# A change to a kernel

A Trainium2 kernel in raw Bass. Each change is traced through the code before it is run; then its result is given, and at the end why.

## The inputs

From the reference program:

~~~python
D_MODEL = 1024
BATCH = 1
SEQ = 1024
DEPTH = 1
DEC_BATCH = 8
DEC_SEQ = 1
PAST_LEN = 1024
PAGE_SIZE = 128
HEAD_DIM = 64
H_A = 8
KV_A = 2
G_A = H_A // KV_A
H_B = 8
WINDOW_A = 128
DILATIONS = ((128, 1), (512, 4), (2048, 16))
WINDOW_B = 2048
BLOCK = 128
BAND = 128
ROT_DIM = HEAD_DIM // 4
ROPE_THETA = 500000.0
Q_A = H_A * HEAD_DIM
K_A = KV_A * HEAD_DIM
Q_B = H_B * HEAD_DIM
D_MIX = Q_A + Q_B
D_IN = Q_A + 2 * K_A + 3 * Q_B
SPLITS = (Q_A, Q_A + K_A, Q_A + 2 * K_A, Q_A + 2 * K_A + Q_B, Q_A + 2 * K_A + 2 * Q_B)
PEER_HEADS = 8
PEER_QDIM = 256
N_KEYS = 128
N_EXPERTS = N_KEYS * N_KEYS
PEER_TOPK = 16
PEER_CHUNK = 128
EPS = 1e-6
kernel_name = 'hymba_swa_sink_dilated_peer_step'
_drawn_inputs = setup_inputs
def setup_inputs(seed: int = 0) -> dict:
    key = jax.random.key(seed)
    ks = jax.random.split(key, 17)
    nrm = lambda k, shape, scale: scale * jax.random.normal(k, shape, jnp.float32)
    w_a_buf = min(WINDOW_A, PAST_LEN)
    w_b_buf = min(WINDOW_B, PAST_LEN)
    return {
        'x_prompt': nrm(ks[0], (BATCH, SEQ, D_MODEL), 1.0),
        'x_sample': nrm(ks[1], (DEC_BATCH, DEC_SEQ, D_MODEL), 1.0),
        'cache_swa_kv': nrm(ks[2], (DEPTH, DEC_BATCH, w_a_buf, 2, KV_A, HEAD_DIM), 1.0),
        'cache_dil_kv': nrm(ks[3], (DEPTH, DEC_BATCH, w_b_buf, 2, H_B, HEAD_DIM), 1.0),
        'attn_norm': 1.0 + nrm(ks[4], (DEPTH, D_MODEL), 0.02),
        'w_in': nrm(ks[5], (DEPTH, D_MODEL, D_IN), D_MODEL ** -0.5),
        'sinks': nrm(ks[6], (DEPTH, H_A), 0.5),
        'out_norm_a': 1.0 + nrm(ks[7], (DEPTH, Q_A), 0.02),
        'out_norm_b': 1.0 + nrm(ks[8], (DEPTH, Q_B), 0.02),
        'w_out': nrm(ks[9], (DEPTH, D_MIX, D_MODEL), D_MIX ** -0.5),
        'ffn_norm': 1.0 + nrm(ks[10], (DEPTH, D_MODEL), 0.02),
        'peer_w_q': nrm(ks[11], (DEPTH, D_MODEL, PEER_HEADS * PEER_QDIM), D_MODEL ** -0.5),
        'peer_sub_keys': nrm(ks[12], (DEPTH, PEER_HEADS, 2, N_KEYS, PEER_QDIM // 2), (PEER_QDIM // 2) ** -0.5),
        'peer_u': nrm(ks[13], (DEPTH, N_EXPERTS, D_MODEL), D_MODEL ** -0.5),
        'peer_v': nrm(ks[14], (DEPTH, N_EXPERTS, D_MODEL), PEER_HEADS ** -0.5),
        'final_norm': 1.0 + nrm(ks[15], (D_MODEL,), 0.02),
    }
def setup_inputs(seed=0):
    import zlib
    import numpy as np
    out = dict(_drawn_inputs(seed))
    spreads = {}
    factors = {'sinks': 6.324,
     'out_norm_a': 10.429,
     'out_norm_b': 10.375,
     'ffn_norm': 10.481,
     'final_norm': 8.112}
    for name, (base, spread) in spreads.items():
        noise = np.random.default_rng([zlib.crc32(name.encode()), seed]).standard_normal(out[name].shape)
        drawn = base * np.exp(spread * noise) if base else spread * noise
        out[name] = jnp.asarray(drawn.astype(out[name].dtype))
    for name, factor in factors.items():
        out[name] = (out[name] * factor).astype(out[name].dtype)
    return out
~~~

## The kernel

This version passes the check below. Parts that the changes do not touch are left out, as marked.

~~~python
from contextlib import ExitStack
import concourse.bass as bass
from concourse import mybir
F32 = mybir.dt.float32
U32 = mybir.dt.uint32
I32 = mybir.dt.int32
ALU = mybir.AluOpType
ACT = mybir.ActivationFunctionType
AX_X = mybir.AxisListType.X
P = 128
D = 1024
NT = 8
NS = 8
KD = D // P
HD = 64
D_IN = 2304
HEADS = 8
# ... lines 18 to 23 left out
QA, KVA, QB, KB, VB_, END = 0, 512, 768, 1280, 1792, 2304
COLS = {"kva": (KVA, 256), "kb": (KB, 512), "vb": (VB_, 512), "qa": (QA, 512), "qb": (QB, 512)}
CHUNKS = ("kva", "kb", "vb", "qa", "qb")
SAMPLE = NT
GROUPS = ((0,), (1, 2), (3, 4), (5, 6), (7, SAMPLE))
ORDER = tuple(t for g in GROUPS for t in g)
OI = {t: i for i, t in enumerate(ORDER)}
RU, RV = 6, 7
ROWS = 3
NEAR = 3
LAG = 18
WIDE = 264
SC_SLOTS = 4
SLOTS = 4
SLOT = {t: (i - 1) % SLOTS for t, i in OI.items()}
# ... lines 39 to 52 stand in the diff
W_AT = {x: (b, i) for b in range(4) for i, x in enumerate(W_LOADS[b])}
# ... lines 54 to 56 left out
    return sum(rows_of(t) for t in group)
def prompt_of(group):
    return tuple(t for t in group if t != SAMPLE)
def projection_stages(g):
    out, later = [], []
    def ripe(now):
        for item in [x for x in later if x[0] <= now]:
            out.append(item[1])
            later.remove(item)
    now = 0
    for t in GROUPS[g]:
        out += [("xq", t, 0), ("xg", t, 0)]
    for c, half in PARTS:
        if c == CHUNKS[0] and half:
            out += [("xm", g, 0), ("xr", g, 0)]
        for t in GROUPS[g]:
            out.append(("z", (c, half), t))
            now += 1
            ripe(now)
            if half:
                later.append((now + 1, ("ze", c, t)))
                if c != "vb" and t != SAMPLE:
                    later += [(now + 2, ("zt", c, t)), (now + 3, ("zv", c, t))]
    ripe(now + 1)
    ripe(now + 2)
    ripe(now + 3)
    return out
def attention_stages(t):
    blocks = t + 1
    out = []
    if t == 0:
        for a in range(HEADS + 1):
            if a < HEADS:
                out += [("s", t, a, 0, 0.8, 0.0), ("sm", t, a, 0, 0.0, 2.0), ("se", t, a, 0, 0.0, 0.0)]
            if a:
                out += [("p", t, a - 1, 0, 1.4, 0.0), ("pe", t, a - 1, 0, 0.0, 0.0), ("v", t, a - 1, 0, 1.1, 0.0),
                        ("vd", t, a - 1, 0, 0.0, 0.6), ("vo", t, a - 1, 0, 0.0, 0.0)]
    else:
        for a in range(HEADS):
            out += [("s", t, a, 0, 0.5 + 0.22 * blocks, 0.0), ("sm", t, a, 1, 0.0, 1.2 + 0.14 * blocks),
                    ("se", t, a, 0, 0.0, 0.0), ("p", t, a, 1 if t < 4 else 2, 0.8 + 0.4 * blocks, 0.0),
                    ("pe", t, a, 1, 0.0, 0.0), ("v", t, a, 1, 0.6 + 0.28 * blocks, 0.0), ("vd", t, a, 0, 0.0, 0.6),
                    ("vo", t, a, 1, 0.0, 0.0)]
    return out + norm_stages(t)
# ... lines 101 to 112 left out
def output_stages(g):
    first = [[("o", t, 0, 0, 7.0, 0.0), ("o", t, 1, 0, 7.0, 0.0)] for t in GROUPS[g]]
    out = list(first[0])
    for i, t in enumerate(GROUPS[g]):
        after = first[i + 1] if i + 1 < len(first) else [None, None]
        out += [("ox", t, 0, 2, 0.0, 1.3), after[0], ("os", t, 0, 1, 0.0, 0.0), ("on", t, 0, 1, 0.0, 3.0), after[1],
                ("oh", t, 0, 0, 0.0, 1.4), ("ht", t, 0, 1, 3.2, 0.0), ("hv", t, 0, 1, 0.0, 0.0)]
    return [s for s in out if s]
def ranking_stages(g):
    group = GROUPS[g]
    wide = 3.3 if len(group) == 1 else 3.9
    keys = 0.4 * len(group)
    def scores(h):
        out = []
        for i in (2 * h, 2 * h + 1):
            out += [("q", g, i, 0, wide, 0.0), ("qe", g, i, 1, 0.0, 0.0), ("k", g, i, 1, keys, 0.0),
                    ("ke", g, i, 1, 0.0, 0.0)]
        return out
    def ranks(h):
        out = []
        tiles = prompt_of(group)
        for t in tiles:
            out += [("r0", g, h, 0, 0.0, 3.3, t), ("r1", g, h, 0, 0.0, 2.2, t)]
        out += [("r2", g, h, 0, 0.0, 1.9, tiles), ("r3", g, h, 0, 0.0, 2.0, tiles)]
        return out + [("ge", g, h, 0, 0.0, 0.0), ("gd", g, h, 1, 0.0, 0.9)]
    out = scores(0)
    for h in range(HEADS):
        one, other = ranks(h), scores(h + 1) if h + 1 < HEADS else []
        while one or other:
            if len(one) >= len(other):
                out.append(one.pop(0))
            else:
# ... lines 145 to 157 stand in the diff
def pick_u(p):
# ... lines 159 to 168 left out
    last = pick_u(p - 1) if p else None
# ... lines 170 to 184 left out
    kind, a, b = s[:3]
    sample = SAMPLE in (a, b) if kind in ("ze", "z") else a == SAMPLE
    n = a + 1 if kind in ("s", "sm", "se", "p", "pe", "v") else 0
    first = n == 1
# ... lines 189 to 217 left out
def merged(queues):
    queues = [list(q) for q in queues]
    spread = (1.0, SPREAD)
    def work(q):
        return sum(time for s in q for _, time in times_of(s))
    total = [work(q) for q in queues]
    out = []
    while any(queues):
        i = max((i for i, q in enumerate(queues) if q), key=lambda i: -(1.0 - work(queues[i]) / total[i]) * spread[i])
# ... lines 227 to 250 stand in the diff
    if kind == "s":
        return (last("zv") + last("ze") if b == 0 else []) + items("sm", two) + items("vo", two) + last("ox")
    if kind == "sm":
        return at("s", a, b) + items("p", two) + (last("z") + last("nt") + last("ht") if b == 0 else [])
    if kind == "se":
        return at("sm", a, b)
    if kind == "p":
        return at("se", a, b) + items("pe", two) + (last("zv") + last("hv") + last("ng") if b == 0 else [])
    if kind == "pe":
        return at("p", a, b) + items("v", two) + (last("z") if b == 0 else [])
    if kind == "v":
        return at("pe", a, b) + items("vo", two)
# ... lines 263 to 268 left out
    if kind == "qe":
        return at("q", a, b) + last("k")
# ... lines 271 to 277 stand in the diff
        return last("r1")
# ... lines 279 to 285 stand in the diff
        "sin": last("v") + last("oh") + last("n3"), "ssc": last("smul") + last("sm"), "ssm": last("ssc"), "sse": last("ssm"),
# ... lines 287 to 289 left out
def weights_of(n):
# ... lines 291 to 297 left out
    else:
# ... lines 299 to 317 stand in the diff
    def __init__(self):
        self.on_pe = {}
        self.order = {e: [] for e in ENGINES}
# ... lines 321 to 327 stand in the diff
        self.part_end, self.begins = {}, {}
# ... lines 329 to 338 left out
        self.ends = {}
# ... lines 340 to 414 left out
        ready = 0.0
# ... lines 416 to 422 left out
        if BASE[n][0] in ("smul", "spv") and BASE[n][2] == 0:
# ... lines 424 to 500 left out
        for kind, q, time in self.picks[e][self.pick[e]:self.pick[e] + 40]:
# ... lines 502 to 507 left out
        for n, i, time in self.parts[e][self.base[e]:self.base[e] + 12]:
# ... lines 509 to 511 left out
    def send(self):
# ... lines 513 to 515 left out
        ready = self.pool
        if k == "u":
# ... lines 518 to 520 left out
            key = (n, len(times_of(BASE[n])) - 1)
            if key not in self.part_end:
# ... lines 523 to 529 stand in the diff
            ready = max(ready, done + HOP)
# ... lines 531 to 587 left out
        for kind, p, _ in self.picks["DVE"][self.pick["DVE"]:]:
# ... lines 589 to 593 left out
        for kind, x in self.order[e]:
# ... lines 595 to 601 left out
        at = [(self.part_end[n, len(times_of(s)) - 1], 0, n, ("stage", s)) for n, s in enumerate(BASE)]
# ... lines 603 to 611 left out
Z_ITEMS = [(s[1][0], s[2]) for s in BASE if s[0] == "z" and s[1][1]]
Z_PARTS = {s[1:3]: i + 1 for i, s in enumerate(s for s in BASE if s[0] == "z")}
ZI = {x: i for i, x in enumerate(Z_ITEMS)}
ZBUF = {x: i for i, x in enumerate(x for x in Z_ITEMS if x[0] != "vb" or x[1] == SAMPLE)}
ROPED = {x: i for i, x in enumerate(x for x in Z_ITEMS if x[0] != "vb")}
ZT = {x: i for i, x in enumerate(x for x in Z_ITEMS if x[0] != "vb" and x[1] != SAMPLE)}
# ... lines 618 to 635 left out
PE_PLACES = [p for p in range(PLACES) if ON_PE.get(p)]
PE_ORD = {p: i for i, p in enumerate(PE_PLACES)}
# ... lines 638 to 646 left out
def build(nc, x_all, xT_all, cache_swa, cache_dil, w_in, sinks, w_out, w_q, keys, peer_u, peer_v, ident, gain_cols,
          ffn_gain, final_gain, rope_cs, mask_b, mask_a, mask_sb, mask_sa, iota16, eye8, eye_tok, head_mask, h_rows,
          y_p, y_s, swa_p, dil_p, swa_s, dil_s):
    with ExitStack() as ctx:
        def sb(name, shape, dt=F32):
# ... lines 652 to 654 left out
        def sem(name):
            return ctx.enter_context(nc.semaphore(name))
        def need(eng, s, n):
            if n > 0:
                eng.wait_ge(s, n)
        def scratch(name, shape):
            return nc.dram_tensor(name, shape, F32, kind="Internal").ap()
# ... lines 662 to 667 left out
        KTB = sb("KTB", [P, 4, D])
        VB = sb("VB", [P, NT, 512])
        kTA = sb("kTA", [P, NEAR, P])
        vA = sb("vA", [P, NEAR, P])
        u_ring = sb("u_ring", [P, RU, D])
        v_ring = sb("v_ring", [P, RV, D])
        wbuf = sb("wbuf", [P, 4, 2048])
        T = sb("T", [P, 2, KD * WIDE])
        qT = sb("qT", [P, 2, KD, P])
        S = sb("S", [P, D + 256])
        PT = sb("PT", [P, 10, P])
        o_all = sb("o_all", [P, D])
        accs = sb("accs", [P, ROWS, D])
        hb = sb("hb", [P, ROWS, D])
# ... lines 682 to 692 left out
        idn = sb("idn", [P, P])
# ... lines 694 to 700 left out
        ss = sb("ss", [P, NT + 1])
# ... lines 702 to 737 left out
        wz = sb("wz", [P, NS, 8])
# ... lines 739 to 749 stand in the diff
        xT = {t: x.rearrange("p (k n) -> p k n", k=KD) for t, x in xT_flat.items()}
        hT = [T[:, g % 2, 0:KD * width_of(group)].rearrange("p (k n) -> p k n", k=KD)
# ... lines 752 to 763 stand in the diff
        s_q = rest[:, 1024:2048]
# ... lines 765 to 786 left out
        acc = pb("acc", [P, D])
        pS = pb("pS", [P, D])
        pT = pb("pT", [P, D])
        pM = pb("pM", [P, 512])
        pA = pb("pA", [P, 512])
        c_in = sem("c_in")
        c2_in = sem("c2_in")
# ... lines 794 to 799 stand in the diff
        x2_out = sem("x2_out")
# ... lines 801 to 812 left out
        x_mm = sem("x_mm")
        x_g = sem("x_g")
        z_mm = sem("z_mm")
        z_ev = sem("z_ev")
        z_rope = sem("z_rope")
        zt_mm = sem("zt_mm")
        zt_ev = sem("zt_ev")
        a_s = sem("a_s")
        a_max = sem("a_max")
        a_exp = sem("a_exp")
        a_t = sem("a_t")
        a_te = sem("a_te")
        a_pv = sem("a_pv")
        a_rd = sem("a_rd")
        a_o = sem("a_o")
# ... lines 828 to 830 left out
        n_t = sem("n_t")
        n_T = sem("n_T")
# ... lines 833 to 837 left out
        h_T = sem("h_T")
# ... lines 839 to 880 left out
        Z_UPTO = [sum(len(CHUNKS) * len(GROUPS[i]) for i in range(g + 1)) for g in range(len(GROUPS))]
        ZT_UPTO = [sum(4 * sum(t != SAMPLE for t in GROUPS[i]) for i in range(g + 1))
                   for g in range(len(GROUPS))]
        def stores_of(slot, x):
            return sum(ZBUF[y] % 2 == slot and (y[1] == SAMPLE or y[0] == "kb" or y == ("kva", NT - 1))
                       for y in Z_ITEMS[:ZI[x] + 1] if y in ZBUF)
# ... lines 887 to 898 stand in the diff
                        sp.wait_ge(q_mm, 16 * wg + 2 * (wpart + 1))
# ... lines 900 to 909 stand in the diff
                else:
                    sp.dma_start(wbuf[:, b, :], w_q[:, 2048 * part:2048 * (part + 1)]).then_inc(wt_in[b], 16)
            next_load = {}
            for b in range(4):
                for i in range(len(W_LOADS[b]) - 1):
                    at = user_of(W_LOADS[b][i])
                    kind, g, part = W_LOADS[b][i + 1]
                    if kind == "out" and g == LAST and part[0] == 0:
                        at = ("sfo", 0, 0)
                    next_load.setdefault(at, []).append((b, i + 1))
            def load_xT(t):
# ... lines 921 to 926 stand in the diff
                sp.dma_start(s_x, x_all[NT * P:NT * P + NS, :]).then_inc(sx2_in, 16)
            def cache_copy(r):
                n = 1023 * D
                src = cache_dil[r:r + 1].rearrange("r s n -> r (s n)")[:, D:D + n]
                dst = dil_s[r:r + 1].rearrange("r s n -> r (s n)")[:, 0:n]
                sp.dma_start(dst.rearrange("r (a b) -> (r a) b", a=176),
                             src.rearrange("r (a b) -> (r a) b", a=176)).then_inc(cache_out, 16)
            def store_z(c, t):
                rows = slice(t * P, (t + 1) * P)
                if t == SAMPLE:
                    c0, w = COLS[c]
                    slot = ZBUF[c, t] % 2
                    if c == "vb":
# ... lines 940 to 958 stand in the diff
                for slot in range(2):
# ... lines 960 to 1018 left out
            def sample_masks():
                for dst, src in ((s_mB, mask_sb), (s_mA, mask_sa), (s_hm, head_mask)):
                    sp.dma_start(dst, src).then_inc(smask_in, 16)
            def sample_values(r):
# ... lines 1023 to 1026 left out
                for dst, src in cache_rows(s_v, r, 1):
                    sp.dma_start(dst, src).then_inc(sv_in, 16)
# ... lines 1029 to 1049 stand in the diff
                if what == "stage":
# ... lines 1051 to 1109 left out
        def _(pool):
# ... lines 1111 to 1127 left out
            def rows_at(pick):
                if pick[0] == "s":
# ... lines 1130 to 1137 stand in the diff
                        pool.wait_ge(h_out, 16)
# ... lines 1139 to 1147 left out
        def _(pe):
            seen = {"ze": 0, "zv": 0, "ox": 0, "hv": 0, "ng": 0, "ke": 0, "sm": 0, "pe": 0, "vo": 0}
# ... lines 1150 to 1159 stand in the diff
                if half == 0:
                    if c == CHUNKS[0]:
# ... lines 1162 to 1178 stand in the diff
                i = ZT[c, t]
# ... lines 1180 to 1193 stand in the diff
                rows = slice(64 * par, 64 * par + 64)
                if a == 0:
                    pe.wait_ge(z_ev, seen["ze"])
                    pe.wait_ge(zt_ev, seen["zv"])
                    need(pe, o_x2, seen["ox"])
                if t == 0:
# ... lines 1200 to 1202 left out
                    pe.matmul(pS[:, base + 256:base + 384], qT[rows, 0, p, :], kTA[rows, 0, :],
                              start=True, stop=True).then_inc(a_s, 1)
# ... lines 1205 to 1220 stand in the diff
                A, par = 8 * t + a, a % 2
                pe.wait_ge(a_exp, A + 1)
                if a == 0:
                    need(pe, zt_ev, seen["zv"])
                    need(pe, h_T, seen["hv"])
                    need(pe, n_T, seen["ng"])
                if t == 0:
                    need(pe, a_te, A - 1)
                    pe.transpose(pT[:, 512 * par:512 * par + P], S[:, 640 * par:640 * par + P], idn[:, :])
                    pe.transpose(pT[:, 512 * par + P:512 * par + 2 * P], S[:, 640 * par + 256:640 * par + 384],
                                 idn[:, :]).then_inc(a_t, 1)
                    return
# ... lines 1233 to 1237 left out
                m.then_inc(a_t, 1)
            def values(t, a):
                A, p, par = 8 * t + a, a // 2, a % 2
                cols = slice(p * P + par * HD, p * P + par * HD + HD)
# ... lines 1242 to 1248 stand in the diff
                    return
# ... lines 1250 to 1254 left out
                m.then_inc(a_pv, 1)
# ... lines 1256 to 1283 left out
            def queries(g, i):
                n = 16 * g + i
                b, j = W_AT["q", g, i // 2]
                if i % 2 == 0:
# ... lines 1288 to 1294 stand in the diff
                                  hT[g][:, k, :], start=(k == 0), stop=(k == KD - 1))
# ... lines 1296 to 1340 left out
            def weigh(p):
                v = pick_v(p)
                t, entry = tile_of(v), V_ENTRY[p]
# ... lines 1344 to 1349 stand in the diff
                    w, R = wz[:, v[1], :], NS
# ... lines 1351 to 1397 left out
        def _(act):
            seen = {"z": 0, "nt": 0, "s": 0, "v": 0, "p": 0, "r1": 0}
            def copy(out, in_, scale=1.0):
# ... lines 1401 to 1413 stand in the diff
                if c == "vb" and t != SAMPLE:
# ... lines 1415 to 1421 stand in the diff
                    (x[1] == SAMPLE or x[0] == "kb" or x == ("kva", NT - 1)) and ZBUF[x] % 2 == j % 2 for x in older))
                if c == "qa":
# ... lines 1424 to 1430 stand in the diff
                    copy(dst[0:R, 0:w], src, g).then_inc(z_ev, 1)
# ... lines 1432 to 1450 stand in the diff
                act.wait_ge(a_max, A + 1)
# ... lines 1452 to 1457 left out
            def probs_out(t, a):
# ... lines 1459 to 1462 left out
                if t == 0:
                    need(act, a_pv, A - 1)
                    copy(PT[:, 5 * par:5 * par + 2, :], pT[:, 512 * par:512 * par + 256].rearrange(
                        "p (b n) -> p b n", b=2)).then_inc(a_te, 1)
# ... lines 1467 to 1470 left out
                copy(PT[:, 8:10, :], pM[:, 256:512].rearrange("p (b n) -> p b n", b=2)).then_inc(a_te, 1)
# ... lines 1472 to 1478 stand in the diff
                    g = GROUP_OF[t]
# ... lines 1480 to 1483 left out
                copy(o_all[:, p * HD + par * 256:p * HD + par * 256 + HD], src[:, 64:128],
                     arden[:, b, 1:2]).then_inc(a_o, 1)
# ... lines 1486 to 1615 left out
        def _(dve):
# ... lines 1617 to 1637 left out
            def x_gain(t):
# ... lines 1639 to 1643 left out
                dve.tensor_tensor(xT[t], xT[t], gain, ALU.mult).then_inc(x_g, 1)
            def x_scale(g):
# ... lines 1646 to 1652 stand in the diff
                if c == "vb":
                    return
# ... lines 1655 to 1661 stand in the diff
                tmp = [rtmp[0:R, i, 0:heads * 8].rearrange("p (h d) -> p h d", h=heads) for i in range(4)]
# ... lines 1663 to 2020 left out
    rows = np.concatenate([np.arange(896, 1024), np.arange(512, 896, 4), np.arange(0, 512, 16)])
# ... lines 2022 to 2040 left out
def kernel(x_prompt, x_sample, cache_swa_kv, cache_dil_kv, attn_norm, w_in, sinks, out_norm_a, out_norm_b,
# ... lines 2042 to 2070 left out
    for name in _INS:
        a = np.ascontiguousarray(arrays[name])
        feeds[f"in_{name}"] = a
        args.append(nc.dram_tensor(f"in_{name}", a.shape, mybir.dt.from_np(a.dtype), kind="ExternalInput").ap())
    for name, shape in _OUTS:
# ... lines 2076 to 2082 left out
~~~

## The check

Each version is built for the chip and then run in the instruction-level simulator with its race detector on. The run must end, and the outputs must be finite and agree with the reference within bounds. A version can fail by a data race, a semaphore race, a deadlock, NaN or inf, wrong values, a read of memory that it has not written, or a refusal by the build. The simulator fills memory that was never written with NaN and refuses most reads of bytes that still belong to an earlier tile.

## Change 1, to the kernel above

~~~diff
--- before.py
+++ after.py
@@ -39,14 +39,18 @@
 PLACE_IN_GROUP = {t: s for g in GROUPS for s, t in enumerate(g)}
 GROUP_OF = {t: g for g, group in enumerate(GROUPS) for t in group}
 PARTS = tuple((c, half) for c in CHUNKS for half in range(2))
-IN_0 = [("in", 0, x) for x in PARTS]
+EARLY = 1
+HELD = [("kva", 0)] + [x for x in PARTS if x[0] not in ("kva", "kb")]
 LAST = len(GROUPS) - 1
-W_LOADS = [IN_0[0::4] + [("out", 0, (1, 0))], IN_0[1::4] + [("out", 0, (1, 1))],
-           IN_0[2::4] + [("out", 0, (0, 0))], IN_0[3::4] + [("out", 0, (0, 1))]]
+W_LOADS = [[("in", 0, ("kva", 1)), ("out", 0, (1, 0))], [("in", 0, ("kb", 0)), ("out", 0, (1, 1))],
+           [("in", 0, ("kb", 1)), ("out", 0, (0, 0))], [("out", 0, (0, 1))]]
 for _g in range(len(GROUPS)):
+    if _g > EARLY:
+        for _b in range(2):
+            W_LOADS[2 + _b] += [("in", _g, (c, _b)) for c in CHUNKS]
     if _g:
         for _b in range(2):
-            W_LOADS[2 + _b] += [("in", _g, (c, _b)) for c in CHUNKS] + [("out", _g, (0, _b))]
+            W_LOADS[2 + _b] += [("out", _g, (0, _b))]
             W_LOADS[_b] += [("out", _g, (1, _b))]
     for _b in range(2):
         W_LOADS[_b] += [("q", _g, h) for h in range(_b, HEADS, 2)]
@@ -145,13 +149,16 @@
                 out.append(other.pop(0))
     return out
 def base_of(g):
-    out = projection_stages(g)
+    out = projection_stages(g) if g != EARLY else []
     for t in prompt_of(GROUPS[g]):
         out += attention_stages(t)
     return out + (sample_stages() if SAMPLE in GROUPS[g] else [])
-PHASES = [(base_of(0) + output_stages(0),)]
+RANKING_0 = ranking_stages(0)
+FIRST_HEAD = [s[0] for s in RANKING_0].index("r3") + 1
+PHASES = [(projection_stages(0),),
+          (attention_stages(0) + output_stages(0) + RANKING_0[:FIRST_HEAD], projection_stages(EARLY))]
 for _g in range(1, len(GROUPS)):
-    PHASES += [(ranking_stages(_g - 1), base_of(_g)), (output_stages(_g),)]
+    PHASES += [(ranking_stages(_g - 1)[FIRST_HEAD if _g == 1 else 0:], base_of(_g)), (output_stages(_g),)]
 PHASES.append((ranking_stages(LAST) + [(kind, 0, 0) for kind in ("sr0", "sr1", "sr2", "sr3", "sge", "sgd")],))
 AHEAD = NT * P
 PLACES = NT * P + NS + LAG + 8
@@ -227,24 +234,56 @@
         out.append(queues[i].pop(0))
     return out
 SPREAD = 1.8
-BASE = [s for phase in PHASES for s in merged(phase)]
-AT = {s[:3] + tuple(s[6:7]): n for n, s in enumerate(BASE)}
-def inputs_of(n):
-    s = BASE[n]
+SLACK = 2.0
+HOP = 0.15
+def filled(first, second):
+    taken = second.index(("z", ("kb", 1), GROUPS[EARLY][-1])) + 1
+    lines, known, out = (first, second), ({}, {}), []
+    for line, inputs in zip(lines, known):
+        at = places_in(line)
+        inputs.update({n: inputs_of(n, line, at) for n in range(len(line))})
+    ends, free, next_ = ({}, {}), {}, [0, 0]
+    def begin(i):
+        n = next_[i]
+        ready = max([ends[i][m] + HOP for m in known[i][n]], default=0.0)
+        return max(ready, free.get(times_of(lines[i][n])[0][0], 0.0))
+    while next_[0] < len(first) or next_[1] < len(second):
+        i = 0
+        if next_[0] == len(first):
+            i = 1
+        elif next_[1] < len(second):
+            i = 1 if begin(1) + times_of(second[next_[1]])[0][1] <= begin(0) + SLACK else 0
+            if first[next_[0]][0] == "n1" and next_[1] < taken:
+                i = 1
+        n = next_[i]
+        now = begin(i)
+        for on, time in times_of(lines[i][n]):
+            now = free[on] = max(now, free.get(on, 0.0)) + time
+        ends[i][n] = now
+        next_[i] += 1
+        out.append(lines[i][n])
+    return out
+def places_in(stages):
+    return {s[:3] + tuple(s[6:7]): n for n, s in enumerate(stages)}
+def inputs_of(n, stages, places):
+    s = stages[n]
     kind, a, b = s[:3]
     def at(*key):
-        return [AT[key]] if key in AT else []
+        return [places[key]] if key in places else []
     def last(*kinds):
-        return [m for m in range(n) if BASE[m][0] in kinds][-1:]
+        return [m for m in range(n) if stages[m][0] in kinds][-1:]
     def items(k, back):
-        before = [m for m in range(n) if BASE[m][0] == k]
+        before = [m for m in range(n) if stages[m][0] == k]
         return before[-back:-back + 1] if back > 1 else before[-1:]
     two = 2 if kind in ("s", "sm", "p", "pe", "v", "vd") and a == 0 else 1
+    early = kind in ("z", "zt") and GROUP_OF[b] == EARLY
     if kind == "z":
-        return at("xg", b, 0) + last("ze") + last("sm") + last("ox")
+        return at("xg", b, 0) + last("ze") + ([] if early else last("sm") + last("ox"))
     if kind == "ze":
         return at("z", (a, 1), b) + last("zt") + at("xr", GROUP_OF[b], 0)
     if kind == "zt":
+        if early:
+            return at("ze", a, b) + last("zv")
         return at("ze", a, b) + items("zv", 2) + last("pe") + last("hv") + last("ng")
     if kind == "zv":
         return at("zt", a, b)
@@ -271,7 +310,7 @@
     if kind == "k":
         return at("qe", a, b)
     if kind == "ke":
-        return at("k", a, b) + [m for m in range(n) if BASE[m][0] == "r0"][-len(prompt_of(GROUPS[a])) - 1:-len(prompt_of(GROUPS[a]))]
+        return at("k", a, b) + [m for m in range(n) if stages[m][0] == "r0"][-len(prompt_of(GROUPS[a])) - 1:-len(prompt_of(GROUPS[a]))]
     if kind == "r0":
         return at("ke", a, 2 * b + 1)
     if kind == "ge":
@@ -279,7 +318,8 @@
     if kind == "gd":
         return at("ge", a, b)
     return {
-        "xq": last("nt") + (last("v") if a % 2 else []), "xg": at("xq", a, 0), "xm": last("xq") + last("vo"), "xr": last("xm"),
+        "xq": last("nt") + (last("v") if a % 2 else []), "xg": at("xq", a, 0),
+        "xm": last("xq") + (last("vo") if a != EARLY else []), "xr": last("xm"),
         "n1": last("vo") + last("so") + last("p"), "n2": last("n1"), "n3": last("n2"), "nt": last("n3") + last("pe"),
         "ng": last("nt"), "o": last("ng") + last("ox") + last("sm"), "ox": last("o"), "os": last("ox") + last("nt"),
         "on": last("os"), "oh": last("on"), "ht": last("oh") + last("ng") + last("hv"), "hv": last("ht"),
@@ -299,19 +339,20 @@
         chunks = []
     out = []
     for chunk in chunks:
-        b, i = W_AT[chunk]
-        if i:
+        if chunk in W_AT and W_AT[chunk][1]:
+            b, i = W_AT[chunk]
             out.append(AT[user_of(W_LOADS[b][i - 1])])
     return out
 def user_of(chunk):
     kind, g, part = chunk
     if kind == "in":
-        return "z", part, GROUPS[g][-1]
+        return "z", part, GROUPS[max(g, EARLY)][-1]
     if kind == "out":
         return "o", GROUPS[g][-1], part[0]
     return "q", g, 2 * part + 1
+BASE = [s for phase in PHASES for s in (filled(*phase) if phase[-1] == projection_stages(EARLY) else merged(phase))]
+AT = places_in(BASE)
 ENGINES = ("PE", "ACT", "DVE")
-HOP = 0.15
 PACE = 2.9
 FETCH = 12.0
 class Planner:
@@ -321,7 +362,7 @@
         self.free = dict.fromkeys(ENGINES, 0.0)
         self.parts = {e: [(n, i, time) for n, s in enumerate(BASE) for i, (on, time) in enumerate(times_of(s)) if on == e]
                       for e in ENGINES}
-        self.inputs = [inputs_of(n) for n in range(len(BASE))]
+        self.inputs = [inputs_of(n, BASE, AT) for n in range(len(BASE))]
         self.weights = [weights_of(n) for n in range(len(BASE))]
         self.frees = [m for x in self.weights for m in x]
         self.base = dict.fromkeys(ENGINES, 0)
@@ -523,7 +564,12 @@
                 return False
             ready = max(ready, self.part_end[key] + (HOP if u[0] == "f" else 12.0))
         older = self.nth[g]
-        if older is not None:
+        if older is None:
+            last = AT["z", HELD[3 if k == "u" else -1], GROUPS[EARLY][-1]]
+            if (last, 0) not in self.part_end:
+                return False
+            ready = max(ready, self.part_end[last, 0] + HOP)
+        else:
             done = self.ends.get(("dot" if k == "u" else "weigh", older[1]))
             if done is None:
                 return False
@@ -739,11 +785,14 @@
         ones = sb("ones", [P, 2])
         s_sink = sb("s_sink", [64, 1])
         s_small = sb("s_small", [64, 9])
+        uRf = u_ring[:, :, :].rearrange("p b n -> p (b n)")
+        vRf = v_ring[:, :, :].rearrange("p b n -> p (b n)")
         rtmp = onehot[:, 0, :, :].rearrange("p a b -> p (a b)").rearrange("p (i n) -> p i n", i=4)
         rest = wbuf[:, 2:4, :].rearrange("p b n -> p (b n)")
         PTf = PT[:, :, :].rearrange("p b n -> p (b n)")
         qTf = qT[:, :, :, :].rearrange("p s b n -> p (s b n)")
         zbuf = [o_all[:, 512 * i:512 * i + 512] for i in range(2)]
+        early_zbuf = [hb[:, 1, 512 * i:512 * i + 512] for i in range(2)]
         xT_flat = {t: T[:, GROUP_OF[t] % 2, GROUPS[GROUP_OF[t]].index(t) * D:(GROUPS[GROUP_OF[t]].index(t) + 1) * D]
                    for t in range(NT)}
         xT_flat[SAMPLE] = xT8[:, :]
@@ -752,12 +801,31 @@
               for g, group in enumerate(GROUPS)]
         def squares_of(t):
             R = rows_of(t)
+            if GROUP_OF[t] == EARLY:
+                buf = hb[:, 2, :] if t == GROUPS[EARLY][0] else accs[:, 2, :]
+                return buf.rearrange("p (k n) -> p k n", k=KD)
             buf = PTf if GROUPS[GROUP_OF[t]].index(t) % 2 and t != SAMPLE else S
             return buf[:, (D if t == SAMPLE else 0):(D if t == SAMPLE else 0) + KD * R].rearrange("p (k n) -> p k n", k=KD)
         def x2_of(t):
             return s_x if t == SAMPLE else accs[:, t % ROWS, :]
         def h_of(t):
             return S[0:NS, 0:D] if t == SAMPLE else hb[:, t % ROWS, :]
+        def zbuf_of(c, t):
+            return (early_zbuf if GROUP_OF[t] == EARLY else zbuf)[ZBUF[c, t] % 2]
+        def sums_of(g, j):
+            return (pA[:, 128:256] if g == EARLY else pM)[:, 2 * j:2 * j + 2]
+        def turned_at(c, t):
+            i = ZT[c, t] % 2
+            if GROUP_OF[t] == EARLY:
+                return pM[:, 256:512], pA[:, 256:512]
+            return pT[:, 512 * i:512 * i + 256], pT[:, 512 * i + 256:512 * i + 512]
+        def queries_of(t):
+            return hb[:, 2, :].rearrange("p (k n) -> p k n", k=KD) if t == GROUPS[EARLY][-1] else qT[:, t % 2, :, :]
+        def held(part):
+            i, w = HELD.index(part), COLS[part[0]][1]
+            if i == 0:
+                return vRf[:, 6144:6144 + 4 * w]
+            return (uRf if i < 4 else vRf)[:, 2048 * ((i - 1) % 3):2048 * ((i - 1) % 3) + 4 * w]
         def columns(t):
             return slice(P * PLACE_IN_GROUP[t], P * PLACE_IN_GROUP[t] + rows_of(t))
         s_k = rest[:, 0:1024].rearrange("p (s n) -> p s n", s=2)
@@ -794,6 +862,7 @@
         keys_in = sem("keys_in")
         xT_in = [sem(f"xT_in{t}") for t in range(NT + 1)]
         wt_in = [sem(f"wt_in{b}") for b in range(4)]
+        held_in = [sem(f"held_in{i}") for i in range(len(HELD))]
         x_in = [sem(f"x_in{i}") for i in range(ROWS)]
         sx2_in = sem("sx2_in")
         zb_out = [sem(f"zb_out{i}") for i in range(2)]
@@ -887,12 +956,19 @@
         block = ctx.enter_context(nc.Block())
         @block.sync
         def _(sp):
+            def chunk_of(part):
+                c, half = part
+                w = COLS[c][1]
+                c0 = KD * sum(COLS[x][1] for x in CHUNKS[:CHUNKS.index(c)]) + 4 * w * half
+                return w_in[:, c0:c0 + 4 * w]
+            def load_held(part):
+                sp.dma_start(held(part), chunk_of(part)).then_inc(held_in[HELD.index(part)], 16)
             def load_weights(b, i):
                 kind, g, part = W_LOADS[b][i]
                 if i:
                     was, wg, wpart = W_LOADS[b][i - 1]
                     if was == "in":
-                        sp.wait_ge(z_mm, Z_PARTS[wpart, GROUPS[wg][-1]])
+                        sp.wait_ge(z_mm, Z_PARTS[wpart, GROUPS[max(wg, EARLY)][-1]])
                     elif was == "out":
                         sp.wait_ge(o_mm, 2 * OI[GROUPS[wg][-1]] + wpart[0] + 1)
                     else:
@@ -900,10 +976,8 @@
                     if kind == "out" and g == LAST and part[0] == 0:
                         sp.wait_ge(s_fold, 1)
                 if kind == "in":
-                    c, half = part
-                    w = COLS[c][1]
-                    c0 = KD * sum(COLS[x][1] for x in CHUNKS[:CHUNKS.index(c)]) + 4 * w * half
-                    sp.dma_start(wbuf[:, b, 0:4 * w], w_in[:, c0:c0 + 4 * w]).then_inc(wt_in[b], 16)
+                    src = chunk_of(part)
+                    sp.dma_start(wbuf[:, b, 0:src.shape[1]], src).then_inc(wt_in[b], 16)
                 elif kind == "out":
                     c0 = 4096 * part[0] + 2048 * part[1]
                     sp.dma_start(wbuf[:, b, :], w_out[:, c0:c0 + 2048]).then_inc(wt_in[b], 16)
@@ -921,6 +995,8 @@
                 sp.dma_start(xT_flat[t], xT_all[:, D * t:D * t + KD * rows_of(t)]).then_inc(xT_in[t], 16)
             def load_x(t):
                 need(sp, y_out[t % ROWS], 16 * (t // ROWS))
+                if t == GROUPS[EARLY][-1]:
+                    sp.wait_ge(x_mm, EARLY + 1)
                 sp.dma_start(accs[:, t % ROWS, :], x_all[t * P:(t + 1) * P, :]).then_inc(x_in[t % ROWS], 16)
             def load_sample_x():
                 sp.wait_ge(n_s, OI[SAMPLE] + 1)
@@ -940,19 +1016,19 @@
                         sp.wait_ge(z_ev, ZI[c, t] + 1)
                     else:
                         sp.wait_ge(z_rope, ROPED[c, t] + 1)
-                    src = zbuf[slot][0:NS, 0:w]
+                    src = zbuf_of(c, t)[0:NS, 0:w]
                     sp.dma_start(zS_scr[:, c0:c0 + w], src).then_inc(zb_out[slot], 16)
                 elif c == "kb":
                     slot = ZBUF[c, t] % 2
                     sp.wait_ge(z_rope, ROPED[c, t] + 1)
-                    sp.dma_start(dil_p[rows, 0:512], zbuf[slot]).then_inc(zb_out[slot], 16)
+                    sp.dma_start(dil_p[rows, 0:512], zbuf_of(c, t)).then_inc(zb_out[slot], 16)
                 elif c == "vb":
                     sp.wait_ge(z_ev, ZI[c, t] + 1)
                     sp.dma_start(dil_p[rows, 512:1024], VB[:, t, :]).then_inc(row_out, 16)
                 elif c == "kva" and t == NT - 1:
                     slot = ZBUF[c, t] % 2
                     sp.wait_ge(z_rope, ROPED[c, t] + 1)
-                    sp.dma_start(swa_p[:, 0:P], zbuf[slot][:, 0:P]).then_inc(zb_out[slot], 16)
+                    sp.dma_start(swa_p[:, 0:P], zbuf_of(c, t)[:, 0:P]).then_inc(zb_out[slot], 16)
                     sp.dma_start(swa_p[:, P:256], vA[:, t % NEAR, :]).then_inc(row_out, 16)
             def wait_zbuf(g):
                 last = Z_ITEMS[Z_UPTO[g] - 1]
@@ -1029,21 +1105,26 @@
                 sp.dma_start(s_vA, cache_swa[r:r + 1, :].rearrange("r (s n) -> (r s) n", n=256)[:, P:256])\
                   .then_inc(sv_in, 16)
             load_xT(0)
+            load_held(("kva", 0))
             load_weights(0, 0)
-            load_weights(1, 0)
             for dst, src in ((idn[:, :], ident), (gcol[:, :, :], gain_cols)):
                 sp.dma_start(dst, src).then_inc(c_in, 16)
+            load_weights(1, 0)
             load_weights(2, 0)
-            load_weights(3, 0)
             sp.dma_start(rcs[:, :, :], rope_cs).then_inc(c_in, 16)
+            for part in HELD[1:3]:
+                load_held(part)
+            for t in GROUPS[EARLY]:
+                load_xT(t)
+            for part in HELD[3:]:
+                load_held(part)
             for dst, src in ((maskB[:, :], mask_b), (maskA[:, :], mask_a), (sink[:, :], sinks.broadcast_to([P, HEADS])),
                              (hgain[:, :], ffn_gain.broadcast_to([P, D])), (iota[:, :], iota16),
                              (e8[:, :, :], eye8), (tok8[:, :], eye_tok), (hrow[:, :], h_rows), (fgain[:, :], final_gain.broadcast_to([P, D]))):
                 sp.dma_start(dst, src).then_inc(c2_in, 16)
             for r in range(NS):
                 sp.dma_start(s_sink[r * 8:r * 8 + 8, :], sinks.rearrange("a h -> h a")).then_inc(c2_in, 16)
-            for t in GROUPS[1]:
-                load_xT(t)
+            load_weights(3, 0)
             load_xT(SAMPLE)
             copies = list(range(NS))
             for what, s in PLAN_SP:
@@ -1130,8 +1211,11 @@
                     return idxT[:, pick[1]:pick[1] + 1]
                 col = pick[1] % P
                 return idx[:, SLOT[pick[1] // P], col:col + 1]
+            weights_read = {0: Z_PARTS[HELD[3], GROUPS[EARLY][-1]], LAG: Z_PARTS[HELD[-1], GROUPS[EARLY][-1]]}
             for p in range(PLACES):
                 u, v = pick_u(p), pick_v(p)
+                if p in weights_read:
+                    pool.wait_ge(z_mm, weights_read[p])
                 if u is not None:
                     if u == ("s", 0):
                         pool.wait_ge(sx_in, 32 * HEADS)
@@ -1150,10 +1234,17 @@
             def z(part, t):
                 (c, half), g = part, GROUP_OF[t]
                 i = ZI[c, t]
-                b, j = W_AT["in", g, part]
                 w, R = COLS[c][1], rows_of(t)
-                if t == GROUPS[g][0]:
-                    pe.wait_ge(wt_in[b], 16 * (j + 1))
+                if g <= EARLY and part in HELD:
+                    weights = held(part)
+                else:
+                    b, j = W_AT["in", 0 if g <= EARLY else g, part]
+                    weights = wbuf[:, b, 0:4 * w]
+                if t == GROUPS[g][0] and g != EARLY:
+                    if g < EARLY and part in HELD:
+                        pe.wait_ge(held_in[HELD.index(part)], 16)
+                    else:
+                        pe.wait_ge(wt_in[b], 16 * (j + 1))
                     if part == PARTS[0]:
                         need(pe, o_x2, seen["ox"])
                         need(pe, a_max, seen["sm"])
@@ -1162,17 +1253,18 @@
                         pe.wait_ge(x_g, ORDER.index(t) + 1)
                     need(pe, z_ev, i - 1)
                 for k in range(4):
-                    m = pe.matmul(pS[0:R, 512 * (i % 2):512 * (i % 2) + w], xT[t][:, 4 * half + k, :],
-                                  wbuf[:, b, k * w:(k + 1) * w], start=(half == 0 and k == 0),
+                    m = pe.matmul((acc if g == EARLY else pS)[0:R, 512 * (i % 2):512 * (i % 2) + w],
+                                  xT[t][:, 4 * half + k, :], weights[:, k * w:(k + 1) * w], start=(half == 0 and k == 0),
                                   stop=(half == 1 and k == 3), skip_group_check=True)
                 m.then_inc(z_mm, 1)
             def square_sums(g):
-                need(pe, a_o, seen["vo"])
+                if g != EARLY:
+                    need(pe, a_o, seen["vo"])
                 for j, t in enumerate(GROUPS[g]):
                     R, n = rows_of(t), KD
                     pe.wait_ge(x_sq, OI[t] + 1)
                     for k in range(n):
-                        m = pe.matmul(pM[0:R, 2 * j:2 * j + 2], squares_of(t)[:, k, :], ones[:, :], start=(k == 0),
+                        m = pe.matmul(sums_of(g, j)[0:R, :], squares_of(t)[:, k, :], ones[:, :], start=(k == 0),
                                       stop=(k == n - 1))
                 m.then_inc(x_mm, 1)
             def z_transposes(c, t):
@@ -1180,14 +1272,16 @@
                 if i == 0:
                     pe.wait_ge(c_in, 16 * 3)
                 pe.wait_ge(z_rope, ROPED[c, t] + 1)
-                need(pe, zt_ev, i - 1)
-                need(pe, h_T, seen["hv"])
-                need(pe, a_te, seen["pe"])
-                need(pe, n_T, seen["ng"])
-                src = zbuf[ZBUF[c, t] % 2]
+                if GROUP_OF[t] == EARLY:
+                    need(pe, zt_ev, i)
+                else:
+                    need(pe, zt_ev, i - 1)
+                    need(pe, h_T, seen["hv"])
+                    need(pe, a_te, seen["pe"])
+                    need(pe, n_T, seen["ng"])
+                src, out = zbuf_of(c, t), turned_at(c, t)
                 for b in range(1 if c == "kva" else 4):
-                    m = pe.transpose(pT[:, 512 * (i % 2) + b * P:512 * (i % 2) + (b + 1) * P],
-                                     src[:, b * P:(b + 1) * P], idn[:, :])
+                    m = pe.transpose(out[b // 2][:, b % 2 * P:(b % 2 + 1) * P], src[:, b * P:(b + 1) * P], idn[:, :])
                 m.then_inc(zt_mm, 1)
             def scores(t, a):
                 A, p, par = 8 * t + a, a // 2, a % 2
@@ -1205,16 +1299,16 @@
                     return
                 need(pe, a_max, A)
                 need(pe, a_o, A)
-                q = t % 2
+                q = queries_of(t)
                 for b0, b1 in halves_of(blocks_of(t)):
-                    pe.matmul(pS[:, b0 * P:b1 * P], qT[rows, q, 4 + p, :], KTB[rows, p, b0 * P:b1 * P],
+                    pe.matmul(pS[:, b0 * P:b1 * P], q[rows, 4 + p, :], KTB[rows, p, b0 * P:b1 * P],
                               start=True, stop=True)
                 if t % NEAR:
-                    m = pe.matmul(pM[:, 0:256], qT[rows, q, p, :],
+                    m = pe.matmul(pM[:, 0:256], q[rows, p, :],
                                   kTA[rows, t % NEAR - 1:t % NEAR + 1, :].rearrange("p s n -> p (s n)"), start=True, stop=True)
                 else:
                     for k in range(2):
-                        m = pe.matmul(pM[:, k * P:(k + 1) * P], qT[rows, q, p, :], kTA[rows, (t - 1 + k) % NEAR, :],
+                        m = pe.matmul(pM[:, k * P:(k + 1) * P], q[rows, p, :], kTA[rows, (t - 1 + k) % NEAR, :],
                                       start=True, stop=True)
                 m.then_inc(a_s, 1)
             def prob_transposes(t, a):
@@ -1242,7 +1336,7 @@
                 pe.wait_ge(a_te, A + 1)
                 if t == 0:
                     need(pe, a_o, A - 1)
-                    out = pA if par else pM
+                    out = pM[:, 128 * par:128 * par + 128]
                     pe.matmul(out[:, 0:64], PT[:, 5 * par, :], VB[:, 0, cols], start=True, stop=True)
                     pe.matmul(out[:, 64:128], PT[:, 5 * par + 1, :], vA[:, 0, par * HD:(par + 1) * HD],
                               start=True, stop=True).then_inc(a_pv, 1)
@@ -1288,7 +1382,7 @@
                     pe.wait_ge(wt_in[b], 16 * (j + 1))
                 if i == 0:
                     pe.wait_ge(h_T, sum(len(x) for x in GROUPS[:g + 1]))
-                    pe.wait_ge(a_o, 8)
+                    pe.wait_ge(a_o, HEADS)
                 need(pe, k_ev, n)
                 for k in range(KD):
                     m = pe.matmul(pA[:, 0:width_of(GROUPS[g])], wbuf[:, b, k * 256 + i % 2 * P:k * 256 + (i % 2 + 1) * P],
@@ -1344,6 +1438,8 @@
                 upto, own = pe_through(t)
                 first, last = PE_ORD[p] == upto - own, PE_ORD[p] == upto - 1
                 if first:
+                    if PE_ORD[p] == 0:
+                        pe.wait_ge(z_ev, Z_UPTO[EARLY])
                     need(pe, f_acc, OI[t])
                 if v[0] == "s":
                     pe.wait_ge(g_w, SECTIONS["s", 0] + 1)
@@ -1401,13 +1497,14 @@
                 return act.activation(out, in_, ACT.Copy, scale=scale)
             def square(t):
                 act.wait_ge(xT_in[t], 16)
-                need(act, n_t, seen["nt"])
-                need(act, a_t, seen["p"])
-                need(act, a_pv, seen["v"])
+                if GROUP_OF[t] != EARLY:
+                    need(act, n_t, seen["nt"])
+                    need(act, a_t, seen["p"])
+                    need(act, a_pv, seen["v"])
                 act.activation(squares_of(t), xT[t], ACT.Square).then_inc(x_sq, 1)
             def z_out(c, t):
                 i, R, w = ZI[c, t], rows_of(t), COLS[c][1]
-                src = pS[0:R, 512 * (i % 2):512 * (i % 2) + w]
+                src = (acc if GROUP_OF[t] == EARLY else pS)[0:R, 512 * (i % 2):512 * (i % 2) + w]
                 act.wait_ge(z_mm, Z_PARTS[(c, 1), t])
                 act.wait_ge(x_rs, GROUP_OF[t] + 2)
                 g = rs[0:R, t:t + 1]
@@ -1415,7 +1512,7 @@
                     copy(VB[:, t, :], src, g).then_inc(z_ev, 1)
                     return
                 j = ZBUF[c, t]
-                dst = zbuf[j % 2]
+                dst = zbuf_of(c, t)
                 older = [x for x in ZBUF if ZBUF[x] <= j - 2]
                 need(act, zt_mm, sum(x in ZT for x in older))
                 need(act, zb_out[j % 2], 16 * sum(
@@ -1424,7 +1521,8 @@
                     copy(dst[0:R, :].rearrange("p (b a d) -> p a b d", a=2, b=4),
                          src.rearrange("p (a b d) -> p a b d", a=2, b=4), g).then_inc(z_ev, 1)
                 elif c == "kva" and t != SAMPLE:
-                    need(act, a_pv, seen["v"])
+                    if t >= NEAR:
+                        need(act, a_pv, seen["v"])
                     copy(vA[:, t % NEAR, :], src[:, P:256], g)
                     copy(dst[:, 0:P], src[:, 0:P], g).then_inc(z_ev, 1)
                 else:
@@ -1432,19 +1530,24 @@
             def z_transposed(c, t):
                 i = ZT[c, t]
                 act.wait_ge(zt_mm, i + 1)
-                src = pT[:, 512 * (i % 2):512 * (i % 2) + 512]
-                cols = slice(t * P, (t + 1) * P)
                 if c == "kva":
-                    need(act, a_s, seen["s"])
-                    copy(kTA[:, t % NEAR, :], src[:, 0:P]).then_inc(zt_ev, 1)
+                    if t >= NEAR:
+                        need(act, a_s, seen["s"])
+                    copy(kTA[:, t % NEAR, :], turned_at(c, t)[0][:, 0:P]).then_inc(zt_ev, 1)
                     return
-                src = src.rearrange("p (b n) -> p b n", b=4)
                 if c == "kb":
-                    copy(KTB[:, :, cols], src).then_inc(zt_ev, 1)
+                    out = KTB[:, :, t * P:(t + 1) * P]
                 else:
                     half = 0 if c == "qa" else 4
-                    need(act, a_s, seen["s"])
-                    copy(qT[:, t % 2, half:half + 4, :], src).then_inc(zt_ev, 1)
+                    if t > EARLY + 1:
+                        need(act, a_s, seen["s"])
+                    out = queries_of(t)[:, half:half + 4, :]
+                if GROUP_OF[t] != EARLY:
+                    copy(out, pT[:, 512 * (i % 2):512 * (i % 2) + 512].rearrange("p (b n) -> p b n", b=4)).then_inc(zt_ev, 1)
+                    return
+                for b, src in enumerate(turned_at(c, t)):
+                    m = copy(out[:, 2 * b:2 * b + 2, :], src.rearrange("p (b n) -> p b n", b=2))
+                m.then_inc(zt_ev, 1)
             def softmax(t, a):
                 A, par, h = 8 * t + a, a % 2, a // 2 + 4 * (a % 2)
                 b = par if t == 0 else 0
@@ -1472,7 +1575,7 @@
             def head_out(t, a):
                 A, p, par = 8 * t + a, a // 2, a % 2
                 b = par if t == 0 else 0
-                src = pA if t == 0 and par else pM
+                src = pM[:, 128 * par:128 * par + 128] if t == 0 else pM
                 act.wait_ge(a_pv, A + 1)
                 act.wait_ge(a_rd, A + 1)
                 if a == 0:
@@ -1646,7 +1749,7 @@
                 dve.wait_ge(x_mm, g + 1)
                 for j, t in enumerate(GROUPS[g]):
                     R = rows_of(t)
-                    dve.tensor_copy(ss[0:R, t:t + 1], pM[0:R, 2 * j:2 * j + 1])
+                    dve.tensor_copy(ss[0:R, t:t + 1], sums_of(g, j)[0:R, 0:1])
                 cols = slice(GROUPS[g][0], GROUPS[g][-1] + 1)
                 rsqrt(rs[:, cols], ss[:, cols], D, P, len(GROUPS[g])).then_inc(x_rs, 1)
             def rope(c, t):
@@ -1655,7 +1758,7 @@
                 R = rows_of(t)
                 heads = 2 if c == "kva" else 8
                 dve.wait_ge(z_ev, ZI[c, t] + 1)
-                zr = zbuf[ZBUF[c, t] % 2][0:R, 0:heads * HD].rearrange("p (h d) -> p h d", d=HD)[:, :, 0:16]
+                zr = zbuf_of(c, t)[0:R, 0:heads * HD].rearrange("p (h d) -> p h d", d=HD)[:, :, 0:16]
                 lo, hi = zr[:, :, 0:8], zr[:, :, 8:16]
                 cos = rcs[0:R, t:t + 1, 0:8].broadcast_to([R, heads, 8])
                 sin = rcs[0:R, t:t + 1, 8:16].broadcast_to([R, heads, 8])
~~~

### Trace

1. Hunks in order.
- `W_LOADS`, `HELD`: group 1's own input weight loads into wbuf go away, and seven chunks go to u_ring/v_ring.
- `PHASES`, `filled`, `inputs_of`, `user_of`, `BASE`: group 1's projection moves beside tile 0's attention, output and first ranking head.
- Planner and pool: gathers into the rings wait for the held weights.
- `early_zbuf` (hb[:,1]), `squares_of` (hb[:,2], accs[:,2]), `queries_of` (hb[:,2]), `sums_of` (pA), `turned_at` (pM, pA), `acc` for early z.
- SP: `held_in`, startup order, an x_mm wait in `load_x`.
- PE/ACT/DVE: waits dropped for the early group; tile 0's values move to pM[:, 128*par].

2. Held layout. `HELD` is kva0, vb0, vb1, qa0, qa1, qb0, qb1. Index 0 takes v columns 6144 to 7168, which is exactly 7*1024. Indices 1 to 3 take u columns 0 to 6144, exactly 6*1024. Indices 4 to 6 take v columns 0 to 6144. Nothing overlaps or runs out of bounds. Each chunk has one DMA and its own semaphore, and group 0 waits `held_in[...] >= 16`. Group 1 reads the same bytes later on the same PE, so it needs no new load wait.

3. Can a gather overwrite weights still in use? At p=0 the pool waits for qa0 with tile 2, the last reader in u_ring. At p=18 it waits for qb1 with tile 2, the last reader in v_ring. z_mm is attached to matmuls, and the Trainium skill's TensorE page says matmuls complete in program order, so the earlier readers are covered. That v gathers start no sooner than LAG is in left-out lines, though `PLACES` and the planner's wait agree with it.

4. wbuf chain. Buffer 0 holds kva1, then out(1,0). The reload waits `Z_PARTS[wpart, GROUPS[max(wg, EARLY)][-1]]`, so kva1 stays until tile 2 has read it. kb0 and kb1 behave alike. Buffer 3 starts with out(0,1) and needs no wait. Could tile 0's `o` wait for out(0,0) behind an unissued kb1? `filled` forces the second line through ("z", ("kb",1), 2) before `n1`, and `o` follows `n1`. No cycle there.

5. Z order and double buffers. Only group 1's z stages lie in phase 1, so Z order stays group 0 (ZI 0 to 4), then group 1 (5 to 14). Its stored items have ZBUF 4 to 11. For j=4, older is 0 to 2. For j=5 (slot 1), kb0's store requires zb_out[1] >= 16. For j=9, kb0 and kb2 require 32, and kb2's store follows the wait at j=5. The counts match.

6. Early PSUM z. Half 0 of kva1 goes to acc bank 5%2=1 and kva2's to bank 0; `need(pe, z_ev, i - 1)` guards reuse two items later. The first weigh waits `z_ev >= Z_UPTO[EARLY]` = 15, so accumulation in acc cannot meet an early evacuation. x_g is still awaited at kva half 0.

7. Squares. ACT writes hb[:,2] and accs[:,2], PE sums them, and DVE reads pA[:,128:132] after x_mm=2. `load_x(2)` waits x_mm >= 2 before overwriting accs[:,2]. Tile 2's queries enter hb[:,2] only after z_out waited x_rs, which follows x_mm. The h write of tile 2 comes after both attentions. Could the new SP wait deadlock? The startup DMAs have no wait, so only an x load placed before kb0's store could close a cycle. The plan position is in left-out lines.

8. SBUF slots without waits. Tiles 0, 1, 2 take kTA/vA slots 0, 1, 2, so `t >= NEAR` is the right guard. qT[0], qT[1] and hb[:,2] serve tiles 0, 1, 2. Tile 3 reuses qT[1] with `t > EARLY + 1` true, so it waits a_s. hb[:,1] serves early zbuf until transposed. kb stores from it are awaited before qa overwrites the slots, and tile 1's h comes later. KTB and VB are written at distinct tile columns.

9. Early transposes. Order in `projection_stages` at now=n+3 is zv of tile 1, then zt of tile 2. `need(pe, zt_ev, i)` therefore asks only for evacuations already earlier in the list. Four 128-wide blocks fill pM[:,256:512] and pA[:,256:512]; kva uses the first only. Tile 1's probability transposes into pM[:,256:512] wait `zt_ev` at a=0.

10. Values of tile 0. par 0 and 1 now share the pM bank, with `need(pe, a_o, A - 1)`. Could PE write head a while ACT reads head a-1? ACT's list is pe(a-1), vo(a-1), se(a+1), pe(a). PE's `a_te >= A + 1` is met only by pe(a), after vo(a-1) on a strict FIFO engine. This pair is ordered.

11. The riskier pair is in the same banks at different columns. PE's zt writes pM[:,256:512] without any a_o wait, while ACT's vo may read pM[:,0:256]; v(a) may likewise write while zv reads. In pA, q writes columns 0:128 beside zv's read of 256:512. No byte overlaps. The Trainium skill's PSUM page says such a same-bank, same-quadrant overlap in time raises PSUM_COLLISION on the chip. Whether it occurs depends on the planned interleaving, and whether the simulator tests banks or bytes is not settled by the printed lines. This stays open.

12. Does k's PSUM output meet pA[:,128:512]? The key matmul's lines are left out. Its list waits (`at("qe", a, b)`) fit reuse of q's columns 0:128, and the choice of 128:256 for the sums fits that too. No overlap is shown.

13. Planner names. `inputs_of` now takes stages and places. HOP, SLACK and `user_of` are defined before use. `weights_of` skips held chunks by `chunk in W_AT`. RANKING_0 is cut at r3 and continued from the same index, so no stage is lost or doubled.

14. Weighing. Byte-level accesses close: ring reuse by `weights_read`, acc by `z_ev >= 15`, accs by x_mm. The riskiest new access is the early transpose into pM beside tile 0's values. It closes by disjoint columns and zt_ev, but leaves a possible bank conflict, the leading way to fail. Hidden SP placement is second. The forecast is a narrow pass.

Verdict before the run: it passes the check (chance of passing: 56 in 100).

### Result

The version failed with a data race.

~~~text
PsumBankConflict: PSUM bank conflict (core 0): Activation READ(pM) and the earlier PE WRITE(pM) both use PSUM bank 6, partitions 0-31, and nothing orders them: the earlier instruction is PE instruction #157 and engine Activation is only synchronized with PE instructions through #149.
Prior Instruction I-9088 :  PE Matmult out=[dt.float32@pM_set+384:[[512, 128], [1, 128]]] in=[dt.float32@idn_set:[[128, 128], [1, 128]], dt.float32@hb_set+1152:[[3072, 128], [1, 128]]] start_tensor_calc=True stop_tensor_calc=True is_transpose=True tile_size=(128, 128) tile_position=(0, 0) 
Current Instruction I-15133 : ACT Activation wait:S[a_rd]>=6 out=[dt.float32@o_all_set+832:[[1024, 128], [1, 64]]] in=[dt.float32@pM_set+128:[[512, 128], [1, 64]], 0, dt.float32@arden_set+2:[[4, 128], [1, 1]], 0] func=ActivationFunctionType.Copy 
~~~

## Trying a fix

Step 11's open pair: PE #157, the early transpose from hb+1152 into pM+384, against head 5's copy from pM+128 (a_rd>=6), synchronized only through PE #149. Its pA twin endangers queries. Values take pT's parity banks; early transposes get pM alone, without waits inside either chain.

~~~diff
--- before.py
+++ after.py
@@ -818,5 +818,5 @@
             i = ZT[c, t] % 2
             if GROUP_OF[t] == EARLY:
-                return pM[:, 256:512], pA[:, 256:512]
+                return pM[:, 0:256], pM[:, 256:512]
             return pT[:, 512 * i:512 * i + 256], pT[:, 512 * i + 256:512 * i + 512]
         def queries_of(t):
@@ -1321,4 +1321,5 @@
                 if t == 0:
                     need(pe, a_te, A - 1)
+                    need(pe, a_o, A - 1)
                     pe.transpose(pT[:, 512 * par:512 * par + P], S[:, 640 * par:640 * par + P], idn[:, :])
                     pe.transpose(pT[:, 512 * par + P:512 * par + 2 * P], S[:, 640 * par + 256:640 * par + 384],
@@ -1337,5 +1338,5 @@
                 if t == 0:
                     need(pe, a_o, A - 1)
-                    out = pM[:, 128 * par:128 * par + 128]
+                    out = pT[:, 512 * par + 256:512 * par + 384]
                     pe.matmul(out[:, 0:64], PT[:, 5 * par, :], VB[:, 0, cols], start=True, stop=True)
                     pe.matmul(out[:, 64:128], PT[:, 5 * par + 1, :], vA[:, 0, par * HD:(par + 1) * HD],
@@ -1576,5 +1577,5 @@
                 A, p, par = 8 * t + a, a // 2, a % 2
                 b = par if t == 0 else 0
-                src = pM[:, 128 * par:128 * par + 128] if t == 0 else pM
+                src = pT[:, 512 * par + 256:512 * par + 384] if t == 0 else pM
                 act.wait_ge(a_pv, A + 1)
                 act.wait_ge(a_rd, A + 1)
~~~

Values of head a follow a_te >= A + 1 in their bank, and the next same-parity transposes follow a_o >= A - 1, whose head_out is earlier in the list. Early transposes fill 512 columns of pM and wait for every older zt_ev. pA keeps only the sums, ordered before the queries through x_rs. Left-out users of pM or pT during output, and SP placement, are the remaining risks. Chance of passing: 77 in 100.

The patched version passed the check.

The run bears out the patch as a whole; no run tested its hunks alone, the pA one included, and the patched version was not run on a chip. The patch cures the fault: each pair is ordered or in separate banks. "Without waits inside either chain" is false: the added `need(pe, a_o, A - 1)` stands in tile 0's chain.

## Why change 1 failed

Accesses of two engines to PSUM must be ordered by bank and quadrant, whatever the columns. The message applies this rule, and the Trainium skill's PSUM page agrees: a TensorE write overlapping a ScalarE read in one bank and quadrant raises PSUM_COLLISION, with mostly wrong reads. A chip would be harmed when the two overlap in time (not run).

Before the change the phase of tile 0's attention held no other group's projection, so no such transpose could fall between `values` and `head_out`.

The trace in hindsight. Step 11 reached the exact pair, "PE's zt writes pM[:,256:512] without any a_o wait, while ACT's vo may read pM[:,0:256]", then left it open. It left unsettled whether the checker compares banks or bytes. The text of the check does not say; the message shows that it compares banks. The planned order did matter: the message shows the transpose as PE #157, past #149, the last PE instruction that ACT is synchronized with, and no `a_o` wait puts it after head 5's copy. Whether the two really overlap in time did not need an answer for the check, because the pair is unordered.

Step 14 then went wrong by closing the access with "disjoint columns and zt_ev"; neither orders PE against `head_out`. Step 9 listed the columns of `turned_at` without comparing banks.

Step 11's further pair, an early transpose's evacuation of pA beside `q`'s write to pA, is also removed in the patched version, where `turned_at` uses only pM for the early group. No message names that pair. Step 7's deadlock question did not come true in the patched version. Step 10's order of values against `head_out` holds.

To carry over. When a change puts a new access into a PSUM bank and quadrant that another engine reads or writes, look for semaphore waits that order the two, in either direction, for every such pair; disjoint columns give no protection within one bank and quadrant.
